# A change to a kernel

A Trainium2 kernel in raw Bass. Each change is traced through the code before it is run; then its result is given, and at the end why.

## The inputs

From the reference program:

~~~python
D_MODEL = 1024
BATCH = 1
SEQ = 1024
DEPTH = 1
HEAD_DIM = 64
BLOCK = 128
WINDOW = 128
A_Q_HEADS = 8
A_KV_HEADS = 2
A_GROUP = A_Q_HEADS // A_KV_HEADS
B_HEADS = 8
N_BRANCHES = 2
ROPE_THETA = 10000.0
RMS_EPS = 1e-6
_ffn_raw = (8 * D_MODEL + 2) // 3
D_FF = ((_ffn_raw + 255) // 256) * 256
A_Q_W = A_Q_HEADS * HEAD_DIM
A_KV_W = A_KV_HEADS * HEAD_DIM
B_W = B_HEADS * HEAD_DIM
GATE_W = N_BRANCHES * D_MODEL
IN_SPLITS = [A_Q_W, A_KV_W, A_KV_W, B_W, B_W, B_W, B_HEADS, GATE_W]
IN_OFFSETS = list(np.cumsum(IN_SPLITS)[:-1])
IN_W = int(sum(IN_SPLITS))
N_ADA = 6
kernel_name = "hybrid_swa_sink_fox_gated_block"
_drawn_inputs = setup_inputs
def setup_inputs(seed: int = 0) -> dict:
    key = jax.random.key(seed)
    ks = jax.random.split(key, 20)
    f32 = jnp.float32
    nrm = lambda k, shape, s: jax.random.normal(k, shape, f32) * s
    x = nrm(ks[0], (BATCH, SEQ, D_MODEL), 1.0)
    c = nrm(ks[1], (BATCH, D_MODEL), 1.0)
    positions = jnp.broadcast_to(jnp.arange(SEQ, dtype=jnp.int32), (BATCH, SEQ))
    w_ada = nrm(ks[2], (DEPTH, D_MODEL, N_ADA * D_MODEL), 0.5 * D_MODEL ** -0.5)
    b_ada = nrm(ks[3], (DEPTH, N_ADA * D_MODEL), 0.01)
    g_pre_mix = 1.0 + nrm(ks[4], (DEPTH, D_MODEL), 0.05)
    g_post_mix = 1.0 + nrm(ks[5], (DEPTH, D_MODEL), 0.05)
    w_in = nrm(ks[6], (DEPTH, D_MODEL, IN_W), D_MODEL ** -0.5)
    b_f = 1.0 + nrm(ks[7], (DEPTH, B_HEADS), 0.1)
    sinks = nrm(ks[8], (DEPTH, A_Q_HEADS), 0.5)
    w_branch_a = nrm(ks[9], (DEPTH, A_Q_W, D_MODEL), A_Q_W ** -0.5)
    w_branch_b = nrm(ks[10], (DEPTH, B_W, D_MODEL), B_W ** -0.5)
    w_out = nrm(ks[11], (DEPTH, D_MODEL, D_MODEL), D_MODEL ** -0.5)
    g_pre_ffn = 1.0 + nrm(ks[12], (DEPTH, D_MODEL), 0.05)
    g_post_ffn = 1.0 + nrm(ks[13], (DEPTH, D_MODEL), 0.05)
    w_ffn_in = nrm(ks[14], (DEPTH, D_MODEL, 2 * D_FF), D_MODEL ** -0.5)
    w_ffn_out = nrm(ks[15], (DEPTH, D_FF, D_MODEL), D_FF ** -0.5)
    return {"x": x, "c": c, "positions": positions, "w_ada": w_ada, "b_ada": b_ada,
            "g_pre_mix": g_pre_mix, "g_post_mix": g_post_mix, "w_in": w_in, "b_f": b_f,
            "sinks": sinks, "w_branch_a": w_branch_a, "w_branch_b": w_branch_b,
            "w_out": w_out, "g_pre_ffn": g_pre_ffn, "g_post_ffn": g_post_ffn,
            "w_ffn_in": w_ffn_in, "w_ffn_out": w_ffn_out}
def setup_inputs(seed=0):
    import zlib
    import numpy as np
    out = dict(_drawn_inputs(seed))
    spreads = {}
    factors = {'b_ada': 3.299, 'b_f': 4.09, 'sinks': 8.0, 'g_post_ffn': 2.702}
    for name, (base, spread) in spreads.items():
        noise = np.random.default_rng([zlib.crc32(name.encode()), seed]).standard_normal(out[name].shape)
        drawn = base * np.exp(spread * noise) if base else spread * noise
        out[name] = __import__('jax').numpy.asarray(drawn.astype(out[name].dtype))
    for name, factor in factors.items():
        out[name] = (out[name] * factor).astype(out[name].dtype)
    return out
~~~

## The kernel

This version passes the check below. Parts that the changes do not touch are left out, as marked.

~~~python
from contextlib import ExitStack
import math
import concourse.bass as bass
from concourse import mybir
F32 = mybir.dt.float32
F32R = mybir.dt.float32r
BF16 = mybir.dt.bfloat16
I32 = mybir.dt.int32
ALU = mybir.AluOpType
ACT = mybir.ActivationFunctionType
P = 128
HALF = 64
NT = 512
# ... lines 14 to 19 left out
BR_BANK = (4, 5, 6, 3)
TERMS = ((0, 0), (0, 1), (1, 0))
def hybrid_layer(nc, x, c, positions, w_ada, b_ada, g_pre_mix, g_post_mix, w_in, b_f, sinks,
                 w_branch_a, w_branch_b, w_out, g_pre_ffn, g_post_ffn, w_ffn_in, w_ffn_out,
                 inv_freq, out):
    S, D = x.shape[1], x.shape[2]
    NTOK = S // P
    KD = D // P
    CH = S // NT
    FT = w_ffn_out.shape[1] // P
    DFF = FT * P
    HD = HALF
    A_Q, A_KV, B_H = sinks.shape[1], 2, b_f.shape[1]
# ... lines 33 to 35 left out
    C_QB = C_VA + A_KV * HD
    C_KB = C_QB + B_H * HD
    C_VB = C_KB + B_H * HD
    C_F = C_VB + B_H * HD
    C_G = C_F + B_H
    VB_W, VA_W = B_H * HD, A_KV * HD
    WV = VB_W + B_H + VA_W
    SM = 1.0 / math.sqrt(HD)
    assert (S, D, HD, VB_W, A_Q, B_H) == (1024, 1024, 64, 512, 8, 8)
    oT_dram = nc.dram_tensor("oT_dram", (8, P, S), F32, kind="Internal").ap()
# ... lines 46 to 48 left out
    KB = 1024
    def at(name, off, shape, dt=F32):
        return nc.alloc_sbuf_tensor_at(name, shape, dt, offset=base + off)
# ... lines 52 to 61 left out
    ones = small("ones", [P, P])
# ... lines 63 to 65 left out
    pcols = small("pcols", [P, 88])
# ... lines 67 to 83 left out
    credit = small("credit", [P, 8])
# ... lines 85 to 92 left out
    R0 = W0 + 24 * KB
    R_SIZE = nc.sbuf_usable_end - base - R0
    assert R_SIZE >= int(128.5 * KB), R_SIZE
    act_hl = [at(f"act_{s}", H0 + i * 32 * KB, [P, KD, S], F32R) for i, s in enumerate(("hi", "lo"))]
    wraw = at("wraw", W0, [P, 2, KD, P])
    w_hl = [at(f"w_{s}", W0 + (1 + i) * 8 * KB, [P, 2, KD, P], F32R) for i, s in enumerate(("hi", "lo"))]
    CS = 72 * KB + 8 * KD * WV
# ... lines 100 to 124 left out
    row_at = [107 * KB, CS + 8 * KB, 104 * KB, 108 * KB, 85 * KB, 79 * KB, 72 * KB, 32 * KB]
    s_row = [at(f"s_row{i}", R0 + o, [P, 2, (i + 1) * P]) for i, o in enumerate(row_at)]
    rope_at = (R0 + CS + 8 * KB, R0 + 100 * KB)
    rope_ab = [[at(f"rope_{s}{n}", o + 2 * i * KB, [P, NT]) for i, s in enumerate("ab")] for n, o in enumerate(rope_at)]
    ostage = [at(f"ostage{i}", R0 + CS + (12 + 2 * i) * KB, [P, NT]) for i in range(2)]
# ... lines 130 to 149 stand in the diff
    SLOTS = 6
    HELD = 3
    w2_at = [R0 + 96 * KB, W0, W0 + 12 * KB, H0, H0 + 12 * KB, H0 + 24 * KB]
    ah_at = [R0 + CS + 8 * KB] + [o + 8 * KB for o in w2_at[1:]]
    w2_hl = [[at(f"w2_{s}{n}", o + 4 * i * KB, [P, D], F32R) for i, s in enumerate(("hi", "lo"))]
             for n, o in enumerate(w2_at)]
# ... lines 156 to 160 left out
    A_T, B_P = 2 * NTOK, 4
    NG = 2 * A_T + B_P * 3 * NTOK
    N_S = A_T + B_P * NTOK
    def step0(pb):
        return 2 * A_T + 3 * NTOK * pb
# ... lines 166 to 170 left out
    o_step = [2 * t + 1 for t in range(A_T)]
# ... lines 172 to 188 left out
    def group_cols(gp):
        is_a, _, g, _, kb = group_parts(gp)
        if is_a:
            return 2 * P if g == 0 else NT
        return P * (4 * g + 4 - max(4 * g, kb))
    def stored(u):
        return u if u < A_T else A_T + (u - A_T) // 2
    UNIT_PAIR = {0: 0, 2: 1, 3: 2, 4: 3}
    chunks = [(n, ch) for n in range(5) for ch in range(CH)]
# ... lines 198 to 204 stand in the diff
        return 1 if j >= 14 and (j - 14) % 4 == 1 else 7
    def chunk_dst(j):
        n, ch = chunks[j]
        cols = slice(ch * NT, (ch + 1) * NT)
# ... lines 209 to 212 left out
        return [a[:, cols] for a in (kb_hl, qb_hl)[(n - 5) % 2][(n - 5) // 2 % 2]]
    def rope_slot(j):
        return 1 if j >= 2 and j % 2 == 0 else 0
    fills = {8: ([-4], -3), 9: ([-2], -1), 10: (list(range(8)), 11), 11: ([12, 13, 14, 15], 16),
             12: ([17, 18, 19, 20], 21), 13: ([22, 23, 24, 25], 26)}
# ... lines 218 to 223 stand in the diff
        for s, gp in enumerate(steps):
            mm_at[gp].append((j, 3 * KD * s // len(steps), 3 * KD * (s + 1) // len(steps)))
# ... lines 226 to 233 stand in the diff
    N_ADA = 4 * KD
    def h_bank(g):
        return g % 4 if g < 2 * KD else 2 + g % 2
# ... lines 237 to 241 left out
    def free_slot(eng, m):
        half, j = divmod(m - SLOTS, FT)
        if j < FT - HELD:
            eng.wait_ge(slot_used, (FT - HELD) * half + j + 1)
        else:
            eng.wait_ge(z_ready, 4 * half + 4)
# ... lines 248 to 252 left out
    with ExitStack() as ctx:
        PS = ctx.enter_context(nc.psum_tensor("PS", [P, 8, NT], F32))
        def sem(name):
            return ctx.enter_context(nc.semaphore(name))
# ... lines 257 to 259 left out
        ada2_in = [sem("ada2_in0"), sem("ada2_in1")]
        wv_in = [sem(f"wv_in{k}") for k in range(KD)]
        w_in_s = [sem("w_in_s0"), sem("w_in_s1")]
# ... lines 263 to 265 left out
        ada_used, ada_taken, acc_ready = sem("ada_used"), sem("ada_taken"), sem("acc_ready")
        ada_prod = sem("ada_prod")
# ... lines 268 to 275 left out
        w_hi_ok, w_split = sem("w_hi_ok"), sem("w_split")
        proj_ready, proj_hi, proj_taken = sem("proj_ready"), sem("proj_hi"), sem("proj_taken")
        rope_sum, rope_hi, rope_done = sem("rope_sum"), sem("rope_hi"), sem("rope_done")
        s_ready, s_taken, p_ready, norm_ok = sem("s_ready"), sem("s_taken"), sem("p_ready"), sem("norm_ok")
        grp_ready, grp_hi, grp_lo = sem("grp_ready"), sem("grp_hi"), sem("grp_lo")
# ... lines 281 to 287 stand in the diff
        wo_hi_ok, wo_split, m_hi_ok, m_split = sem("wo_hi_ok"), sem("wo_split"), sem("m_hi_ok"), sem("m_split")
        gcol_ok, diag_ok, grow_ready, grow_ok = sem("gcol_ok"), sem("diag_ok"), sem("grow_ready"), sem("grow_ok")
# ... lines 290 to 303 left out
        w_in_v = w_in[0].rearrange("(k p) n -> p k n", p=P)
        w_ada_v = w_ada[0].rearrange("(k p) n -> p k n", p=P)
        w_out_v = w_out[0].rearrange("(k p) n -> k p n", p=P)
        w_a_v = w_branch_a[0].rearrange("(f g d) n -> f d g n", f=2, d=HD)
        w_b_v = w_branch_b[0].rearrange("(k p) n -> p k n", p=P)
# ... lines 309 to 312 left out
        UNIT = 48
        @block.sync
        def _(sp):
# ... lines 316 to 337 left out
            def load_unit(n):
# ... lines 339 to 342 left out
                elif n < 5:
                    for f, col in enumerate((C_QA + UNIT_PAIR[n] * HD, C_QA + (UNIT_PAIR[n] + 4) * HD)):
                        sp.dma_start(wraw[:, n % 2, :, f * HD:(f + 1) * HD],
                                     w_in_v[:, :, col:col + HD]).then_inc(w_in_s[n % 2], 16 + 16 * f)
                else:
                    col = (C_KB, C_QB)[(n - 5) % 2] + (n - 5) // 2 * P
                    sp.dma_start(wraw[:, n % 2], w_in_v[:, :, col:col + P]).then_inc(w_in_s[n % 2], UNIT)
            def load_forget(pb):
                if pb == 0:
                    sp.wait_ge(cum_taken, CH)
                    sp.dma_start(ncum_dram, ncum[:, :]).then_inc(cum_out, 16)
                    sp.wait_ge(cum_out, 16)
                    sp.wait_ge(proj_taken, N_ROPE)
                else:
                    sp.wait_ge(s_taken, A_T + NTOK * pb)
# ... lines 358 to 362 left out
                load_unit(n)
            load_forget(1)
# ... lines 365 to 401 stand in the diff
                sp.wait_ge(x1_ok, t + 1)
                sp.dma_start(x1_dram[t], x1[:, t % 2]).then_inc(x1_out[t % 2], 16)
                if t + 2 < NTOK:
                    sp.dma_start(xr[:, t % 2], x_v[t + 2]).then_inc(xr_in[t % 2], 16)
            with sp.Fori(0, FT - 1) as it:
                for j in range(2):
                    n = N_FF + 2 + j
                    sp.wait_ge(w_split, it * 2 + (n - 1))
                    sp.dma_start(wraw[:, n % 2], w_fi_v[:, :, bass.ds(it * P + (P + j * DFF), P)])\
                        .then_inc(w_in_s[n % 2], UNIT)
            sp.wait_ge(xn_ok, 2 + NTOK)
            for m in range(DOWN):
# ... lines 414 to 416 left out
                if m == 1:
                    sp.wait_ge(ff_ready, 4 * FT)
                    for i in range(2):
                        sp.wait_ge(x1_out[i], 16 * (NTOK // 2))
# ... lines 421 to 433 left out
        def _(pool):
# ... lines 435 to 462 left out
            def split_unit(slot, loads, n, att=False):
                pool.wait_ge(w_in_s[slot], loads)
                if not att:
                    take_wait()
                pool.tensor_copy(w_hl[0][:, slot], wraw[:, slot]).then_inc(w_hi_ok, 1)
                pool.wait_ge(w_hi_ok, n + 1)
# ... lines 469 to 477 stand in the diff
                pool.wait_ge(proj_taken, j + 1)
                pool.tensor_tensor(a[:, :], a[:, :], b[:, :], ALU.add).then_inc(rope_sum, 1)
                pool.wait_ge(rope_sum, j + 1)
                pool.tensor_copy(hi, a[:, :]).then_inc(rope_hi, 1)
                pool.wait_ge(rope_hi, j + 1)
                pool.tensor_tensor(lo, a[:, :], hi.bitcast(F32), ALU.subtract).then_inc(rope_done, 1)
# ... lines 484 to 500 left out
            for gp in range(-4, NG):
                for r in range(N_S):
                    if s_step[r] + 2 == gp:
                        normalise(r)
                for j in evac_at[gp]:
                    if j < N_ROPE:
# ... lines 507 to 526 stand in the diff
                cols = slice(half * NT, (half + 1) * NT)
                pool.wait_ge(h_tmp, g + 1)
                pool.tensor_tensor(act_hl[1][:, k, cols], htmp2[:, g % 2], act_hl[0][:, k, cols].bitcast(F32), ALU.subtract)\
# ... lines 530 to 539 left out
            for m in range(DOWN):
                n = m % SLOTS
                cols = slice(NT * (m // FT), NT * (m // FT) + NT)
                pool.wait_ge(ah_hi_ok, m + 1)
                pool.tensor_tensor(ah_hl[n][1][:, :], act_ff[:, m % FT, cols], ah_hl[n][0][:, :].bitcast(F32),
                                   ALU.subtract).then_inc(ah_split, 1)
# ... lines 546 to 549 left out
        def _(act):
# ... lines 551 to 562 left out
            def h_hi_part(g, scale, shift):
                act.wait_ge(xt_ready, g + 1)
                k, half = g % KD, g // KD % 2
# ... lines 566 to 632 left out
            def out_send(u):
                if u < A_T:
                    a, i = u // NTOK, u % NTOK
                    act.wait_ge(o_taken, u + 1)
                    act.dma_start(oT_dram[2 * a:2 * a + 2, :, i * P:(i + 1) * P].rearrange("l p n -> p l n"),
                                  ostage[u % 2][:, 0:2 * P].rearrange("p (l n) -> p l n", l=2)).then_inc(o_out[u % 2], 16)
                elif u % 2 == 1:
                    st = stored(u)
                    pb, g = (st - A_T) // 2, (st - A_T) % 2
                    act.wait_ge(o_taken, u + 1)
                    act.dma_start(oT_dram[4 + pb, :, g * NT:(g + 1) * NT], ostage[st % 2][:, :]).then_inc(o_out[st % 2], 16)
# ... lines 644 to 647 left out
            for gp in range(-4, NG + 2):
                if 0 <= gp < NG:
                    group_hi(gp)
                for u, at_step in enumerate(o_step):
# ... lines 652 to 658 stand in the diff
                for r in range(N_S):
                    if s_step[r] + 1 == gp:
                        exps(r)
# ... lines 662 to 694 stand in the diff
                for hb in range(2):
                    act.wait_ge(grow_ready, 2 * i + hb + 1)
                    nc.scalar.activation(grow[:, i, hb * NT:(hb + 1) * NT], PS[:, 6 + hb], ACT.Copy).then_inc(grow_ok, 1)
            def y_squares(t):
# ... lines 699 to 702 left out
                else:
                    act.wait_ge(m_split, 2 * KD)
# ... lines 705 to 736 left out
            def down_hi(m):
                n = m % SLOTS
                cols = slice(NT * (m // FT), NT * (m // FT) + NT)
# ... lines 740 to 766 left out
        def _(dve):
            step = [0]
            def link(ins):
# ... lines 770 to 781 stand in the diff
                nc.vector.tensor_scalar(var[:, cols], ssq[:, cols], 1.0 / D, EPS, ALU.mult, ALU.add).then_inc(var_ok, 1)
                dve.wait_ge(rms_ok, half + 1)
                nc.vector.reciprocal(rstd[:, cols], rms[:, cols]).then_inc(rstd_ok, 1)
            dve.wait_ge(bc_in, 64)
            link(nc.vector.tensor_scalar(nsink[:, :], sinkb[:, :], -1.0, None, ALU.mult))
            dve.wait_ge(prow_ready, 1)
            nc.vector.tensor_copy(pcols[:, :], PS[:, 5, 0:88]).then_inc(pcols_ok, 1)
            dve.wait_ge(pcols_ok, 1)
            for j in range(4):
                dve.wait_ge(ada_in[j % 2], 16 * (j // 2 + 1))
                if j >= 2:
                    dve.wait_ge(ada_used, j - 1)
# ... lines 794 to 808 left out
            def h_lo_part(g, scale, shift, tmp):
                k, half = g % KD, g // KD % 2
# ... lines 811 to 814 left out
                cols = slice(half * NT, (half + 1) * NT)
# ... lines 816 to 835 left out
            def rope_products(j):
                bank, ch = chunk_bank(j), chunks[j][1]
                cols = slice(ch * NT, (ch + 1) * NT)
# ... lines 839 to 864 left out
            def score_stat(r):
                is_a, a, i = score_parts(r)
                src = banks(r)
# ... lines 868 to 912 left out
            def out_add(u):
# ... lines 914 to 918 left out
                else:
                    half = slice(0, HALF) if u % 2 == 0 else slice(HALF, P)
# ... lines 921 to 961 left out
            for gp in range(-4, NG + 1):
                if 0 <= gp < NG:
                    group_lo(gp)
                for u, at_step in enumerate(o_step):
                    if at_step + 1 == gp:
                        out_add(u)
# ... lines 968 to 974 stand in the diff
                for r in range(N_S):
                    if s_step[r] + 2 == gp:
                        denominator(r)
# ... lines 978 to 1019 stand in the diff
            nc.vector.tensor_tensor(gm_col[:, KD:2 * KD], adac[:, 5 * KD:6 * KD], pcols[:, 10 * KD:11 * KD], ALU.mult)
            link(nc.vector.scalar_tensor_tensor(out=a_ffn[:, :], in0=adac[:, 4 * KD:5 * KD], scalar=1.0,
                                                in1=pcols[:, 9 * KD:10 * KD], op0=ALU.add, op1=ALU.mult))
# ... lines 1023 to 1030 left out
            def residual(t):
                b = y_bank(t)
                dve.wait_ge(y_sq, t + 1)
                nc.vector.tensor_scalar(var[:, 8 + t:9 + t], ssq[:, 8 + t:9 + t], 1.0 / D, EPS, ALU.mult, ALU.add).then_inc(y_var, 1)
# ... lines 1035 to 1099 left out
        def _(pe):
            def product(out_ap, lhs, rhs, first, last):
                for i, (a, b) in enumerate(TERMS):
                    ins = nc.tensor.matmul(out_ap, lhs[a], rhs[b], start=first and i == 0, stop=last and i == 2)
                return ins
# ... lines 1105 to 1127 left out
            def values(t):
                cols = slice(t * P, (t + 1) * P)
# ... lines 1130 to 1150 left out
            def project(j, first, end):
                n, ch = chunks[j]
                bank = chunk_bank(j)
                if first == 0:
                    pe.wait_ge(w_split, n + 1)
                    if j == 0:
                        pe.wait_ge(h_lo, 2 * KD)
                    elif j in (5, 6):
                        pe.wait_ge(v_taken, 2 * NTOK)
                    elif j == 7:
                        pe.wait_ge(cum_taken, CH)
                    elif 8 <= j < 10:
                        pe.wait_ge(proj_taken, j - 3)
                    elif j == 10:
# ... lines 1165 to 1170 stand in the diff
                    k, (a, b) = m // 3, TERMS[m % 3]
                    ins = nc.tensor.matmul(PS[:, bank], w_hl[a][:, n % 2, k], act_hl[b][:, k, ch * NT:(ch + 1) * NT],
                                           start=(m == 0), stop=(m == 3 * KD - 1))
                if end == 3 * KD:
                    ins.then_inc(proj_ready, 1)
            def cumulate(cc):
                if cc == 0:
                    pe.wait_ge(nlf_ok, 1)
                    pe.wait_ge(v_taken, 2 * NTOK)
# ... lines 1180 to 1249 left out
            def times_v(gp):
# ... lines 1251 to 1260 left out
                if is_a:
                    v = [va_hl[:, max(g - 1, 0) + b, h] for b in range(1 if g == 0 else 2)]
                    c0, m = 2 * P * h, 2 * P
                    first, last = True, True
                else:
                    v = [vb_hl[:, kb, 2 * pb + h]]
                    c0, m = NT - n, n
                    first, last = kb == 0, kb == 4 * g + 3
                for b, vv in enumerate(v):
                    both = vv.rearrange("p a d -> p (a d)")
                    cols = slice(b * m, (b + 1) * m)
# ... lines 1272 to 1286 left out
            for gp in range(-4, NG):
# ... lines 1288 to 1293 left out
                if gp < 0:
                    for r in range(N_S):
                        if s_step[r] == gp:
                            scores(r)
                if 0 <= gp + 1 < NG:
# ... lines 1299 to 1355 stand in the diff
                    pe.wait_ge(diag_ok, r + 1)
                    if r >= 2:
                        pe.wait_ge(grow_ok, r - 1)
                    nc.tensor.matmul(PS[:, 6 + r % 2], ones[:, :], diag[:, :, :].rearrange("p a n -> p (a n)"),
                                     start=True, stop=True).then_inc(grow_ready, 1)
            pe.wait_ge(m_split, 2 * KD)
# ... lines 1362 to 1443 left out
def _inverse_frequencies():
    import numpy as np
    half = np.arange(0, 64, 2, dtype=np.float32) / np.float32(64)
# ... lines 1447 to 1463 left out
~~~

## The check

Each version is built for the chip and then run in the instruction-level simulator with its race detector on. The run must end, and the outputs must be finite and agree with the reference within bounds. A version can fail by a data race, a semaphore race, a deadlock, NaN or inf, wrong values, a read of memory that it has not written, or a refusal by the build. The simulator fills memory that was never written with NaN and refuses most reads of bytes that still belong to an earlier tile. The race detector takes semaphore waits and drains, with what follows from them, as order. Queue order serves between TensorE's matmuls and transposes, except in the row-tile case below; on another engine it does not order a compute instruction's write after an earlier compute instruction's read, whatever the distance. It also counts as data races, when nothing orders them, two engines on one PSUM bank and 32-partition quadrant, reads included; two matmuls from different row tiles of one tiling mode into one bank and quadrant; and two Pool instructions in which different Q7 cores both read or both write the same 16 partitions, the cores being counted from each operand's start partition. A wait on an engine's compute instruction covers its earlier compute instructions. Most reads of SBUF or PSUM bytes last written under another tensor's name are refused, padding included.

## Change 1, to the kernel above

~~~diff
--- before.py
+++ after.py
@@ -130,20 +130,27 @@
     fg = [at(f"fg{i}", R0 + 104 * KB + 256 * i, [P, NTOK, B_H]) for i in range(7)]
     absz, ez, onep, lnp, corr, nlf, pref = fg
     ncum = at("ncum", R0 + 106 * KB, [B_H, S])
-    ob_hl = [at(f"ob_{s}", R0 + 32 * i * KB, [P, KD, S], F32R) for i, s in enumerate(("hi", "lo"))]
-    merged = at("merged", R0 + 64 * KB, [P, KD, S])
-    sg = at("sg", R0 + 96 * KB, [P, 4, NT])
+    oa_raw = at("oa_raw", R0 + 40 * KB, [P, 4, S])
+    oa_hl = [at("oa_hi", R0 + 56 * KB, [P, 4, S], F32R), at("oa_lo", R0 + 40 * KB, [P, 4, S], F32R)]
+    ob_raw = at("ob_raw", R0 + 16 * KB, [P, 4, S])
+    ob_hl = [at("ob_hi", R0, [P, 4, S], F32R), at("ob_lo", R0 + 16 * KB, [P, 4, S], F32R)]
+    merged = at("merged", R0 + 72 * KB, [P, KD, S])
+    sg = at("sg", R0 + CS, [P, 4, NT])
     adaraw = at("adaraw", R0 + CS - 8 * KB, [P, 2, KD, P])
-    ada_acc2 = at("ada_acc2", R0 + CS, [P, 2, P])
+    ACC = 6
+    ada_acc2 = at("ada_acc2", R0 + 32 * KB, [P, ACC, P])
     grow = at("grow", R0 + CS, [P, 2, D])
     woraw = at("woraw", R0 + CS + 8 * KB, [P, 2, D])
-    xr = at("xr", R0 + 64 * KB, [P, 2, D])
+    wo_at = [R0 + (40 + 8 * k) * KB for k in range(4)] + [R0 + 8 * k * KB for k in range(4)]
+    wo_hl = [[at(f"wo_{s}{k}", o + 4 * i * KB, [P, D], F32R) for i, s in enumerate(("hi", "lo"))]
+             for k, o in enumerate(wo_at)]
+    xr = at("xr", R0 + CS + 8 * KB, [P, 2, D])
     x1 = at("x1", R0 + 72 * KB, [P, 2, D])
     xn = at("xn", R0 + 80 * KB, [P, 4, D])
     htmp2 = at("htmp2", R0 + 96 * KB, [P, 2, NT])
     junk2 = at("junk2", R0 + 100 * KB, [P, D])
-    junk_x = at("junk_x", R0 + CS + 8 * KB, [P, D])
-    diag = at("diag", R0 + 96 * KB, [P, 4, P])
+    junk_x = at("junk_x", R0 + CS - 8 * KB, [P, D])
+    diag = at("diag", R0 + 36 * KB, [P, 4, P])
     act_ff = at("act_ff", R0, [P, FT, S])
     sl = at("sl", R0 + CS - 8 * KB, [P, 4, NT])
     w2raw = at("w2raw", R0 + 88 * KB, [P, 2, D])
@@ -198,7 +205,9 @@
     for pb in range(B_P):
         chunks += [(5 + 2 * pb, 0), (6 + 2 * pb, 0), (5 + 2 * pb, 1), (6 + 2 * pb, 1)]
     N_ROPE = 10
-    last_chunk = {n: max(j for j, c in enumerate(chunks) if c[0] == n) for n in range(13)}
+    N_PROJ = len(chunks)
+    chunks += [(13, 0), (13, 1), (14, 0), (14, 1)]
+    last_chunk = {n: max(j for j, c in enumerate(chunks) if c[0] == n) for n in range(15)}
     def chunk_bank(j):
         if j < 10:
             return (0, 1, 2, 3, 4, 5, 6, 7, 4, 5)[j]
@@ -218,6 +227,8 @@
     for pb in range(B_P - 1):
         for nth, (start, steps, gap) in enumerate(((0, 5, 5), (5, 6, 11), (11, 6, 17), (18, 5, 23))):
             fills[14 + 4 * pb + nth] = ([step0(pb) + start + i for i in range(steps)], step0(pb) + gap)
+    for nth, (start, steps, gap) in enumerate(((0, 6, 6), (6, 6, 12), (12, 6, 18), (19, 5, 24))):
+        fills[N_PROJ + nth] = ([step0(B_P - 1) + start + i for i in range(steps)], step0(B_P - 1) + gap)
     mm_at = {gp: [] for gp in range(-4, NG)}
     evac_at = {gp: [] for gp in range(-4, NG + 3)}
     for j, (steps, gap) in fills.items():
@@ -226,8 +237,14 @@
         evac_at[gap].append(j)
     split_at = {gp: [] for gp in range(-4, NG + 3)}
     split_at[5].append(6)
-    for n in range(7, 13):
+    for n in range(7, 16):
         split_at[fills[last_chunk[n - 2]][1]].append(n)
+    oa_step = {step0(B_P - 1) + k: f for f, k in enumerate((7, 9, 11, 14))}
+    ADA_Q = (2, 4, 5, 5, 4, 4, 4, 4)
+    def ada_blocks(q):
+        return range(sum(ADA_Q[:q]), sum(ADA_Q[:q + 1]))
+    def gates_of(q):
+        return 4 * (q - 1)
     N_ATT = 13
     N_BR = 3 * KD
     N_FF = N_ATT + N_BR
@@ -281,7 +298,9 @@
         pv_done, o_half, o_taken, rden_ok = sem("pv_done"), sem("o_half"), sem("o_taken"), sem("rden_ok")
         o_out = [sem(f"o_out{i}") for i in range(2)]
         dve_step, pool_step, act_step = sem("dve_step"), sem("pool_step"), sem("act_step")
+        oa_in, oa_hi_ok, oa_split = sem("oa_in"), sem("oa_hi_ok"), sem("oa_split")
         ob_in, ob_hi_ok, ob_split = sem("ob_in"), sem("ob_hi_ok"), sem("ob_split")
+        wo_early = sem("wo_early")
         g_ready, g_done = sem("g_ready"), sem("g_done")
         br_ready, br_taken, merged_ok = sem("br_ready"), sem("br_taken"), sem("merged_ok")
         wo_in = [sem("wo_in0"), sem("wo_in1")]
@@ -365,37 +384,74 @@
             for n in range(11, 13):
                 load_unit(n)
             load_forget(2)
+            def load_gate_unit(n):
+                q, r = divmod(n - N_ATT, 3)
+                slot, col = n % 2, (q % 4) * 2 * P
+                sp.wait_ge(w_split, n - 1)
+                if r < 2:
+                    c0 = C_G + (q // 4) * D + col + r * P
+                    sp.dma_start(wraw[:, slot], w_in_v[:, :, c0:c0 + P]).then_inc(w_in_s[slot], UNIT)
+                elif q < 4:
+                    for f in range(2):
+                        sp.dma_start(wraw[f * HD:(f + 1) * HD, slot].rearrange("p (g m) n -> p g (m n)", m=2),
+                                     w_a_v[f, :, :, col:col + 2 * P]).then_inc(w_in_s[slot], 16 + 16 * f)
+                else:
+                    sp.dma_start(wraw[:, slot].rearrange("p (g m) n -> p g (m n)", m=2), w_b_v[:, :, col:col + 2 * P])\
+                        .then_inc(w_in_s[slot], UNIT)
+            def load_ada(a):
+                if a >= 2:
+                    sp.wait_ge(acc_ready, 4 + a - 1)
+                c0 = 2 * D + a * P
+                sp.dma_start(adaraw[:, a % 2], w_ada_v[:, :, c0:c0 + P]).then_inc(ada2_in[a % 2], 16)
+            def load_wo(k):
+                if k >= 2:
+                    sp.wait_ge(*((wo_early, k - 1) if k < 6 else (wo_split, k - 5)))
+                sp.dma_start(woraw[:, k % 2], w_out_v[k]).then_inc(wo_in[k % 2], 16)
+            load_gate_unit(13)
+            load_gate_unit(14)
             load_forget(3)
+            sp.wait_ge(s_ready, N_S - NTOK)
+            for i in range(2):
+                sp.wait_ge(o_out[i], 16 * (A_T // 2))
+            for f in range(4):
+                sp.dma_start(oa_raw[:, f], oT_dram[f]).then_inc(oa_in, 16)
+            load_gate_unit(15)
             sp.wait_ge(grp_ready, step0(3) + 8)
-            with sp.Fori(1, KD // 2 + 1) as it:
-                for mm in range(2):
-                    col = it * (2 * P) + (mm - 2) * P
-                    for j in range(3):
-                        n = N_ATT + 3 * mm + j
-                        src = w_in_v[:, :, bass.ds(col + (C_G + j * D), P)] if j < 2 else None
-                        sp.wait_ge(w_split, it * 6 + (n - 1 - 6))
-                        if j < 2:
-                            sp.dma_start(wraw[:, n % 2], src)\
-                                .then_inc(w_in_s[n % 2], UNIT)
-                        else:
-                            for f in range(2):
-                                sp.dma_start(wraw[f * HD:(f + 1) * HD, n % 2, 0:4, :], w_a_v[f, :, :, bass.ds(col, P)])\
-                                    .then_inc(w_in_s[n % 2], 16)
-                            sp.dma_start(wraw[:, n % 2, 4:8, :], w_b_v[:, :, bass.ds(col, P)]).then_inc(w_in_s[n % 2], 16)
-                        for q in ((0,), (1,), (2, 3))[j]:
-                            a = 4 * mm + q
-                            sp.wait_ge(acc_ready, it * 8 + (a + 3 - 8))
-                            sp.dma_start(adaraw[:, a % 2], w_ada_v[:, :, bass.ds(it * (8 * P) + (16 * P + (a - 8) * P), P)])\
-                                .then_inc(ada2_in[a % 2], 16)
-            for k in range(KD):
-                if k >= 2:
-                    sp.wait_ge(wo_split, k - 1)
-                sp.dma_start(woraw[:, k % 2], w_out_v[k]).then_inc(wo_in[k % 2], 16)
+            load_ada(0)
+            load_ada(1)
+            load_gate_unit(16)
+            load_gate_unit(17)
+            sp.wait_ge(pv_done, NG)
+            for i in range(2):
+                sp.wait_ge(o_out[i], 16 * 12)
+            for f in range(4):
+                sp.dma_start(ob_raw[:, f], oT_dram[4 + f]).then_inc(ob_in, 16)
+            for q in range(8):
+                new = [a + 2 for a in ada_blocks(q) if a + 2 < N_ADA]
+                if 0 < q < 7:
+                    load_gate_unit(16 + 3 * q)
+                for a in new[:3]:
+                    load_ada(a)
+                if 0 < q < 7:
+                    load_gate_unit(17 + 3 * q)
+                for a in new[3:]:
+                    load_ada(a)
+                if q < 7:
+                    load_gate_unit(18 + 3 * q)
+                if q == 4:
+                    load_wo(0)
+                    load_wo(1)
+                elif q > 5:
+                    load_wo(q - 4)
+            load_wo(4)
+            load_wo(5)
             for n in (N_FF, N_FF + 1):
                 sp.wait_ge(w_split, n - 1)
                 col = (n - N_FF) * DFF
                 sp.dma_start(wraw[:, n % 2], w_fi_v[:, :, col:col + P]).then_inc(w_in_s[n % 2], UNIT)
-            sp.wait_ge(m_split, 2 * KD)
+            load_wo(6)
+            load_wo(7)
+            sp.wait_ge(wo_split, 4)
             for t in range(2):
                 sp.dma_start(xr[:, t], x_v[t]).then_inc(xr_in[t], 16)
             for t in range(NTOK):
@@ -469,9 +525,19 @@
                 pool.tensor_tensor(w_hl[1][:, slot], wraw[:, slot], w_hl[0][:, slot].bitcast(F32), ALU.subtract)\
                     .then_inc(w_split, 1)
             def split_att(n):
-                if n >= 2:
+                q, r = divmod(n - 2 - N_ATT, 3)
+                if n - 2 in last_chunk:
                     pool.wait_ge(proj_ready, last_chunk[n - 2] + 1)
+                elif n >= 2 and r < 2:
+                    pool.wait_ge(g_ready, gates_of(q) + 2 * r + 2)
+                elif n >= 2:
+                    pool.wait_ge(br_ready, 4 * q + 4)
                 split_unit(n % 2, UNIT * (n // 2 + 1), n, att=True)
+            def split_outputs(f, raw, hl, loaded, hi_ok, split):
+                pool.wait_ge(loaded, 16 * 4)
+                pool.tensor_copy(hl[0][:, f], raw[:, f]).then_inc(hi_ok, 1)
+                pool.wait_ge(hi_ok, f + 1)
+                pool.tensor_tensor(hl[1][:, f], raw[:, f], hl[0][:, f].bitcast(F32), ALU.subtract).then_inc(split, 1)
             def rope_chunk(j):
                 a, b = rope_ab[rope_slot(j)]
                 hi, lo = chunk_dst(j)
@@ -507,20 +573,20 @@
                         rope_chunk(j)
                 for n in split_at[gp]:
                     split_att(n)
-            pool.wait_ge(proj_ready, len(chunks))
-            with pool.Fori(0, KD // 2) as it:
-                for mm in range(2):
-                    for r in range(3):
-                        n = N_ATT + 3 * mm + r
-                        if r == 0:
-                            pool.wait_ge(g_ready, it * 8 + (4 * mm + 4))
-                        elif r == 1:
-                            pool.wait_ge(br_ready, it * 8 + (4 * mm + 4))
-                        else:
-                            pool.wait_ge(g_ready, it * 8 + (4 * mm + 6))
-                        split_unit(n % 2, it * (3 * UNIT) + UNIT * (n // 2 + 1), it * 6 + n)
-            for n, last_use in ((N_FF, g_ready), (N_FF + 1, br_ready)):
-                pool.wait_ge(last_use, 4 + 4 * KD)
+                if gp in oa_step:
+                    pool.wait_ge(s_ready, N_S)
+                    split_outputs(oa_step[gp], oa_raw, oa_hl, oa_in, oa_hi_ok, oa_split)
+            for n in range(16, N_FF):
+                split_att(n)
+                if n in (17, 20, 23, 25):
+                    split_outputs((17, 20, 23, 25).index(n), ob_raw, ob_hl, ob_in, ob_hi_ok, ob_split)
+                if n in (27, 30, 33, 36):
+                    k = (27, 30, 33, 36).index(n)
+                    pool.wait_ge(wo_hi_ok, k + 1)
+                    pool.tensor_tensor(wo_hl[k][1][:, :], woraw[:, k % 2], wo_hl[k][0][:, :].bitcast(F32), ALU.subtract)\
+                        .then_inc(wo_early, 1)
+            for n, last_use, count in ((N_FF, g_ready, gates_of(8)), (N_FF + 1, br_ready, 32)):
+                pool.wait_ge(last_use, count)
                 split_unit(n % 2, UNIT * (n // 2 + 1), n)
             for g in range(2 * KD, 4 * KD):
                 k, half = g % KD, g // KD % 2
@@ -652,7 +718,11 @@
                     if at_step + 1 == gp:
                         out_half(u)
                 for j in evac_at[gp]:
-                    if j >= N_ROPE:
+                    if j >= N_PROJ:
+                        act.wait_ge(proj_ready, j + 1)
+                        act.wait_ge(s_taken, N_S)
+                        nc.scalar.activation(sg[:, j - N_PROJ], PS[:, chunk_bank(j)], ACT.Sigmoid).then_inc(g_done, 1)
+                    elif j >= N_ROPE:
                         act.wait_ge(proj_ready, j + 1)
                         act.wait_ge(s_ready, (8, 16, 24, 32)[(j - N_ROPE) // 4])
                         nc.scalar.activation(chunk_dst(j)[0], PS[:, chunk_bank(j)], ACT.Copy).then_inc(proj_hi, 1)
@@ -662,33 +732,33 @@
                 for u, at_step in enumerate(o_step):
                     if at_step + 2 == gp:
                         out_send(u)
-            act.wait_ge(pv_done, NG)
-            for i in range(2):
-                act.wait_ge(o_out[i], 16 * 12)
-            for p in range(8):
-                act.dma_start(merged[:, p, :], oT_dram[p]).then_inc(ob_in, 16)
-            def gate(m4, m2, j):
-                act.wait_ge(g_ready, m4 + (j + 5))
-                act.wait_ge(merged_ok, m2 + (j % 2 + 1))
+            def gate(q, j):
+                act.wait_ge(g_ready, gates_of(q) + j + 1)
+                act.wait_ge(*((br_taken, 4 * (q - 1) + j + 1) if q < 5 else (merged_ok, 4 * (q - 5) + j + 1)))
                 nc.scalar.activation(sg[:, j], PS[:, j], ACT.Sigmoid).then_inc(g_done, 1)
-            def outputs_hi(p):
-                nc.scalar.activation(ob_hl[0][:, p], merged[:, p], ACT.Copy).then_inc(ob_hi_ok, 1)
-            act.wait_ge(ob_in, 16 * 8)
-            for p in range(8):
-                outputs_hi(p)
-            with act.Fori(0, KD // 2) as it:
-                for mm in range(2):
-                    for j in range(4):
-                        gate(it * 8 + 4 * mm, it * 4 + 2 * mm, j)
+            def wo_hi(k):
+                act.wait_ge(wo_in[k % 2], 16 * (k // 2 + 1))
+                nc.scalar.activation(wo_hl[k][0][:, :], woraw[:, k % 2], ACT.Copy).then_inc(wo_hi_ok, 1)
             def merged_hi(k, half):
                 cols = slice(half * NT, (half + 1) * NT)
+                act.wait_ge(merged_ok, 2 * k + half + 1)
                 nc.scalar.activation(act_hl[0][:, k, cols], merged[:, k, cols], ACT.Copy).then_inc(m_hi_ok, 1)
-            act.wait_ge(br_ready, 4 + 4 * KD)
-            act.wait_ge(merged_ok, 2 + 2 * KD)
-            for k in range(KD):
-                act.wait_ge(wo_in[k % 2], 16 * (k // 2 + 1))
-                nc.scalar.activation(ob_hl[0][:, k], woraw[:, k % 2], ACT.Copy).then_inc(wo_hi_ok, 1)
+            for q in range(1, 8):
+                for j in range(4):
+                    gate(q, j)
+                if q == 4:
+                    act.wait_ge(br_ready, 16)
+                if q >= 4:
+                    wo_hi(q - 4)
+            for k in range(6):
                 merged_hi(k, 0)
+            act.wait_ge(br_ready, 32)
+            wo_hi(4)
+            merged_hi(6, 0)
+            wo_hi(5)
+            merged_hi(7, 0)
+            wo_hi(6)
+            wo_hi(7)
             for k in range(KD):
                 merged_hi(k, 1)
             for i in range(2):
@@ -770,12 +840,7 @@
                 step[0] += 1
                 ins.then_inc(dve_step, 1)
                 dve.wait_ge(dve_step, step[0])
-            nc.vector.memset(credit[:, 0:1], 0.0).then_inc(merged_ok, 2)
             nc.vector.memset(credit[:, 1:2], 0.0).then_inc(ff_ok, 4)
-            nc.vector.memset(credit[:, 2:3], 0.0).then_inc(br_taken, 4)
-            nc.vector.memset(credit[:, 5:6], 0.0).then_inc(g_ready, 4)
-            nc.vector.memset(credit[:, 6:7], 0.0).then_inc(br_ready, 4)
-            nc.vector.memset(credit[:, 7:8], 0.0).then_inc(g_done, 4)
             def norm_rows(half):
                 cols = slice(4 * half, 4 * half + 4)
                 dve.wait_ge(ssq_ok, 4 * half + 4)
@@ -968,7 +1033,7 @@
                 for j in evac_at[gp]:
                     if j < N_ROPE:
                         rope_products(j)
-                    else:
+                    elif j < N_PROJ:
                         dve.wait_ge(proj_hi, j - N_ROPE + 1)
                         hi, lo = chunk_dst(j)
                         nc.vector.tensor_tensor(lo, PS[:, chunk_bank(j)], hi.bitcast(F32), ALU.subtract).then_inc(proj_taken, 1)
@@ -978,42 +1043,53 @@
                 for r in range(N_S):
                     if s_step[r] == gp:
                         score_stat(r)
-            for p in range(8):
-                dve.wait_ge(ob_hi_ok, p + 1)
-                nc.vector.tensor_tensor(ob_hl[1][:, p], merged[:, p], ob_hl[0][:, p].bitcast(F32), ALU.subtract)\
-                    .then_inc(ob_split, 1)
-            with dve.Fori(0, KD // 2) as it:
-                for mm in range(2):
-                    for j in range(4):
-                        a = 4 * mm + j
-                        dve.wait_ge(ada2_in[a % 2], it * 64 + 16 * (a // 2 + 1))
-                        nc.vector.tensor_tensor(adaraw[:, a % 2], adaraw[:, a % 2],
-                                                pcols[:, 0:KD].unsqueeze(2).broadcast_to([P, KD, P]), ALU.mult)\
-                            .then_inc(ada_prod, 1)
-                        dve.wait_ge(ada_prod, it * 8 + (a + 1))
-                        dve.wait_ge(ada_used, it * 8 + (a + 3))
-                        nc.vector.tensor_reduce(out=ada_acc2[:, a % 2], in_=adaraw[:, a % 2].rearrange("p k n -> p n k"),
-                                                op=ALU.add, axis=mybir.AxisListType.X).then_inc(acc_ready, 1)
-                    for j in range(4):
-                        dve.wait_ge(g_done, it * 8 + (4 * mm + j + 5))
-                        dve.wait_ge(br_ready, it * 8 + (4 * mm + j + 5))
-                        nc.vector.tensor_tensor(sg[:, j], PS[:, BR_BANK[j]], sg[:, j], ALU.mult).then_inc(br_taken, 1)
-                    for ch in range(CH):
-                        dve.wait_ge(br_taken, it * 8 + (4 * mm + ch + 7))
-                        nc.vector.tensor_tensor(merged[:, bass.ds(it * 2 + mm, 1), ch * NT:(ch + 1) * NT]
-                                                .rearrange("p a n -> p (a n)"), sg[:, ch], sg[:, 2 + ch], ALU.add)\
-                            .then_inc(merged_ok, 1)
+            def ada_block(a):
+                dve.wait_ge(ada2_in[a % 2], 16 * (a // 2 + 1))
+                nc.vector.tensor_tensor(adaraw[:, a % 2], adaraw[:, a % 2],
+                                        pcols[:, 0:KD].unsqueeze(2).broadcast_to([P, KD, P]), ALU.mult).then_inc(ada_prod, 1)
+                dve.wait_ge(ada_prod, a + 1)
+                if a >= ACC:
+                    dve.wait_ge(ada_used, 4 + a - ACC + 1)
+                nc.vector.tensor_reduce(out=ada_acc2[:, a % ACC], in_=adaraw[:, a % 2].rearrange("p k n -> p n k"),
+                                        op=ALU.add, axis=mybir.AxisListType.X).then_inc(acc_ready, 1)
+            def branch_out(q, j):
+                k, cols = 2 * (q % 4) + j // 2, slice((j % 2) * NT, (j % 2 + 1) * NT)
+                dve.wait_ge(g_done, 4 * q + j + 1)
+                dve.wait_ge(br_ready, 4 * q + j + 1)
+                if q < 4:
+                    nc.vector.tensor_tensor(merged[:, k, cols], PS[:, BR_BANK[j]], sg[:, j], ALU.mult).then_inc(br_taken, 1)
+                else:
+                    nc.vector.tensor_tensor(sg[:, j], PS[:, BR_BANK[j]], sg[:, j], ALU.mult).then_inc(br_taken, 1)
+                    dve.wait_ge(br_taken, 4 * q + j + 1)
+                    nc.vector.tensor_tensor(merged[:, k, cols], merged[:, k, cols], sg[:, j], ALU.add).then_inc(merged_ok, 1)
             def merged_lo(k, half):
                 cols = slice(half * NT, (half + 1) * NT)
                 dve.wait_ge(m_hi_ok, half * KD + k + 1)
                 nc.vector.tensor_tensor(act_hl[1][:, k, cols], merged[:, k, cols], act_hl[0][:, k, cols].bitcast(F32),
                                         ALU.subtract).then_inc(m_split, 1)
-            dve.wait_ge(merged_ok, 2 + 2 * KD)
-            for k in range(KD):
+            def wo_lo(k):
                 dve.wait_ge(wo_hi_ok, k + 1)
-                nc.vector.tensor_tensor(ob_hl[1][:, k], woraw[:, k % 2], ob_hl[0][:, k].bitcast(F32), ALU.subtract)\
+                nc.vector.tensor_tensor(wo_hl[k][1][:, :], woraw[:, k % 2], wo_hl[k][0][:, :].bitcast(F32), ALU.subtract)\
                     .then_inc(wo_split, 1)
-                merged_lo(k, 0)
+            for j in range(4):
+                branch_out(0, j)
+            for q in range(8):
+                for a in ada_blocks(q):
+                    ada_block(a)
+                if q == 7:
+                    for k in range(4):
+                        merged_lo(k, 0)
+                if q > 0:
+                    for j in range(4):
+                        branch_out(q, j)
+            wo_lo(4)
+            merged_lo(4, 0)
+            merged_lo(5, 0)
+            wo_lo(5)
+            merged_lo(6, 0)
+            wo_lo(6)
+            merged_lo(7, 0)
+            wo_lo(7)
             dve.wait_ge(ada_used, 4 + N_ADA)
             link(nc.vector.tensor_tensor(adac[:, 2 * KD:6 * KD], PS[:, 7, 0:N_ADA], pcols[:, 3 * KD:7 * KD], ALU.add))
             nc.vector.tensor_tensor(gm_col[:, 0:KD], adac[:, 2 * KD:3 * KD], pcols[:, 8 * KD:9 * KD], ALU.mult)
@@ -1165,6 +1241,8 @@
                         pe.wait_ge(proj_taken, 8)
                     elif j > 10 and chunk_bank(j) == 1:
                         pe.wait_ge(s_taken, A_T + NTOK * ((j - 14) // 4 + 1))
+                    elif j > N_PROJ:
+                        pe.wait_ge(g_done, 1 if j == N_PROJ + 2 else 3)
                     elif j > 10:
                         pe.wait_ge(proj_taken, j - 1 if chunk_bank(j - 1) == 1 else j)
                 for m in range(first, end):
@@ -1299,57 +1377,59 @@
                     transpose_p(gp + 1)
                 if gp >= 0:
                     times_v(gp)
-            pe.wait_ge(proj_taken, len(chunks))
-            pe.wait_ge(s_taken, N_S)
-            pe.wait_ge(o_taken, len(o_step))
-            pe.wait_ge(grp_lo, NG)
-            with pe.Fori(0, KD // 2) as it:
-                for mm in range(2):
-                    for r in range(3):
-                        n = N_ATT + 3 * mm + r
-                        pe.wait_ge(w_split, it * 6 + (n + 1))
-                        if r < 2:
-                            for ch in range(CH):
-                                j = 2 * r + ch
-                                if j < 3:
-                                    pe.wait_ge(g_done, it * 8 + (4 * mm + j + 1))
-                                else:
-                                    pe.wait_ge(br_taken, it * 8 + (4 * mm + 4))
-                                for k in range(KD):
-                                    ins = product(PS[:, j], [w[:, n % 2, k] for w in w_hl],
-                                                  [a[:, k, ch * NT:(ch + 1) * NT] for a in act_hl], k == 0, k == KD - 1)
-                                ins.then_inc(g_ready, 1)
-                        else:
-                            pe.wait_ge(ob_split, 8)
-                            for j in range(4):
-                                ch = j % 2
-                                if j < 3:
-                                    pe.wait_ge(br_taken, it * 8 + (4 * mm + j + 1))
-                                else:
-                                    pe.wait_ge(g_done, it * 8 + (4 * mm + 8))
-                                for kk in range(4):
-                                    k = 4 * (j // 2) + kk
-                                    ins = product(PS[:, BR_BANK[j]], [w[:, n % 2, k] for w in w_hl],
-                                                  [a[:, k, ch * NT:(ch + 1) * NT] for a in ob_hl], kk == 0, kk == 3)
-                                ins.then_inc(br_ready, 1)
-                        for q in ((), (0, 1), (2, 3))[r]:
-                            a = 4 * mm + q
-                            pe.wait_ge(acc_ready, it * 8 + (a + 5))
-                            nc.tensor.matmul(PS[:, 7, bass.ds(it * 8 + a, 1)], ada_acc2[:, a % 2], ones[:, 0:1],
-                                             start=True, stop=True).then_inc(ada_used, 1)
+            def gates(q):
+                for j in range(4):
+                    n, ch = N_ATT + 3 * q + j // 2, j % 2
+                    pe.wait_ge(w_split, n + 1)
+                    pe.wait_ge(*((g_done, gates_of(q) + j + 1) if j < 3 else (br_taken, 4 * q)))
+                    for k in range(KD):
+                        ins = product(PS[:, j], [w[:, n % 2, k] for w in w_hl],
+                                      [a[:, k, ch * NT:(ch + 1) * NT] for a in act_hl], k == 0, k == KD - 1)
+                    ins.then_inc(g_ready, 1)
+            def branch(q):
+                n = N_ATT + 3 * q + 2
+                pe.wait_ge(w_split, n + 1)
+                pe.wait_ge(oa_split if q < 4 else ob_split, 4)
+                if q == 0:
+                    pe.wait_ge(proj_taken, N_PROJ)
+                    pe.wait_ge(s_taken, N_S)
+                    pe.wait_ge(o_taken, len(o_step))
+                    pe.wait_ge(grp_lo, NG)
+                for j in range(4):
+                    if j == 3:
+                        pe.wait_ge(g_done, 4 * q + 4)
+                    elif q > 0:
+                        pe.wait_ge(br_taken, 4 * (q - 1) + j + 1)
+                    for kk in range(4):
+                        ins = product(PS[:, BR_BANK[j]], [w[:, n % 2, 2 * kk + j // 2] for w in w_hl],
+                                      [o[:, kk, (j % 2) * NT:(j % 2 + 1) * NT] for o in (oa_hl if q < 4 else ob_hl)],
+                                      kk == 0, kk == 3)
+                    ins.then_inc(br_ready, 1)
+            def ada_sum(a):
+                pe.wait_ge(acc_ready, 4 + a + 1)
+                nc.tensor.matmul(PS[:, 7, a:a + 1], ada_acc2[:, a % ACC], ones[:, 0:1], start=True, stop=True)\
+                    .then_inc(ada_used, 1)
+            for q in range(8):
+                if q > 0:
+                    gates(q)
+                branch(q)
+                if q > 0:
+                    for a in (*(ada_blocks(0) if q == 1 else ()), *ada_blocks(q)):
+                        ada_sum(a)
             def out_proj(t, k):
                 b = y_bank(t)
                 for hb in range(2):
                     ins = product(PS[:, b + hb], [a[:, k, t * P:(t + 1) * P] for a in act_hl],
-                                  [w[:, k, hb * NT:(hb + 1) * NT] for w in ob_hl], k == 0, k == KD - 1)
+                                  [w[:, hb * NT:(hb + 1) * NT] for w in wo_hl[k]], k == 0, k == KD - 1)
                 if k == KD - 1:
                     ins.then_inc(y_ready, 1)
-            pe.wait_ge(g_done, 4 + 4 * KD)
-            pe.wait_ge(br_taken, 4 + 4 * KD)
+            pe.wait_ge(g_done, 32)
             for k in range(KD):
-                pe.wait_ge(wo_split, k + 1)
+                pe.wait_ge(*((wo_early, k + 1) if k < 4 else (wo_split, k - 3)))
                 pe.wait_ge(m_split, k + 1)
-                for t in range(3):
+                for t in (0, 2, 1):
+                    if k == 0 and t > 0:
+                        pe.wait_ge(br_taken, 30 if t == 2 else 32)
                     out_proj(t, k)
                 if k >= 4:
                     r = k - 4
~~~

### Trace

1. The diff, hunk by hunk.
 - Layout: oa_raw/oa_lo at R0+40K, oa_hi at 56K, ob_hi at 0, ob_raw/ob_lo at 16K, merged at 72K, sg at CS, ada_acc2 (six slots) at 32K, wo_hl over 40–72K and 0–32K, xr over woraw, junk_x, diag at 36K.
 - Chunks: four gate chunks 26–29 (units 13, 14), their fills, split_at to unit 15, oa_step, ADA_Q.
 - Semaphores: oa_in, oa_hi_ok, oa_split, wo_early are new.
 - SP: unrolled load_gate_unit, load_ada, load_wo, plus oa/ob loads.
 - Pool: split_att extended, split_outputs, a unit loop 16..36 with four wo lo splits.
 - Act: sigmoids for chunks 26–29, gates, wo_hi, merged_hi.
 - DVE: credits dropped, ada_block, branch_out, wo_lo, merged_lo.
 - PE: waits for chunks 28 and 29, gates, branch, ada_sum, out_proj order.

2. Layout. CS = 72K + 8·8·648 = 112.5K. sg is 112.5–120.5K, woraw 120.5–128.5K, within the asserted 128.5K. oa_lo covers oa_raw's bytes: `hl[1][:, f], raw[:, f], hl[0][:, f]` writes slice f in place after hi_ok f+1, and later trips read other slices of raw, so no read finds another name's bytes. Apart from `s_row7` at 32K, the owners of 0–72K during attention are in lines left out.

3. Gate chunks. N_PROJ = 10+16 = 26. chunk_bank gives 26→7, 27→1, 28→7, 29→7. Can chunk 28 overwrite bank 7 before its sigmoid? PE waits g_done 1 (chunk 26 evacuated); chunk 29 waits g_done 3 (28 evacuated). Chunk 27 has bank 1 and waits s_taken 16+8·4 = 48 = N_S. Chunk 26 waits proj_taken 26. All meet the intended increment. The last gap is step0(3)+24 = NG, and Act's loop runs to NG+1, so chunk 29 is evacuated.

4. Gate counts without credits. gates_of(q) = 4(q-1), since q=0 goes through proj_ready. PE gates(1) needs g_done 1, 2, 3 and br_taken 4; gate(q, j) needs g_ready 4(q-1)+j+1. For q=1, j=0: g_ready 1, br_taken 1, which branch_out(0, 0) gives. At q=5 the second wait is merged_ok j+1, given by branch_out(4, j). At q=7: merged_ok 9..12, from branch_out(6). Bank 3 is shared by gate 3 and branch 3: the branch waits g_done 4q+4, and the next gate waits br_taken 4(q+1). Closed.

5. Ada. ADA_Q sums to 32 = N_ADA. ada_block(6) waits ada_used 5, which is ada_sum(0), after branch(1) on PE; branch(1) needs br_taken from branch_out(0), already issued on DVE. a=15 waits ada_used 14, i.e. sum 9, in PE's q=2 batch (6..10), behind only branch_out(1). load_ada(a) waits acc_ready 4+a-1, which is block a-2 finished. No cycle here.

6. Weight units. Layout: wraw viewed as (g m) n puts tile 2g+m at 128-column half m; branch uses `2 * kk + j // 2`, merged uses k = 2(q%4)+j//2, so they agree. split_att(15) waits proj_ready 28, split_att(17) waits br_ready 4, split_att(18) waits g_ready 2. Each frees the w_hl slot just used. load_gate_unit(n) waits w_split n-1, meaning unit n-2 has been split and its raw slot is free.

7. Output weights: who waits on whom? SP's q loop at q=4 issues, in order, load_gate_unit(28), three load_ada, load_gate_unit(29), the rest of the ada loads, load_gate_unit(18+12 = 30), and only then `load_wo(0)` and `load_wo(1)`. Act: gates of q=4, then br_ready 16, then wo_hi(0), which waits `wo_in[0]` ≥ 16. Pool: `for n in range(16, N_FF)` does split_att(n) and, at n=27, `pool.wait_ge(wo_hi_ok, k + 1)` with k=0.

8. Is Pool's wait at n=27 satisfiable? Unit n's split raises w_split to n+1: the passing code's own PE wait for unit n is `w_split, n + 1`. After split_att(27) w_split is 28.
 SP:
 - unit 28 waits w_split 27: met.
 - unit 29 waits 28: met after split 27.
 - unit 30 waits 29, so it needs split_att(28).
 Pool issues split_att(28) only after its n=27 block, which waits wo_hi_ok 1. That needs Act's wo_hi(0), which needs load_wo(0), which stands behind unit 30's wait on SP. The cycle is Pool → Act → SP → Pool.

9. Does anything break that cycle? split_outputs increments oa_split and ob_split, and the wo lo pass increments wo_early, so none of them adds to w_split. The only printed DMA into woraw is in load_wo, and k=0 has no earlier call: `if q == 4` sits after `if q < 7: load_gate_unit(18 + 3 * q)`. Nothing but wo_hi(k) raises wo_hi_ok. A queue runs its instructions in order, so SP cannot pass its semaphore wait to reach load_wo(0), nor Pool its own. The cycle holds.

10. Is the point reached? Split 27 waits n-2 = 25, giving q=4, r=0: g_ready 12+2 = 14, from gates(4) j=1. That needs unit 25, split earlier, and g_done 14, from gate(4, 1) of the previous round's numbering: g_done 4·3+2, i.e. gate(3, 1). Act reaches that with br_taken 10, from branch_out(2). All upstream. So Pool arrives at n=27 and stops there, on every schedule.

11. Remaining places. wo_hl 0–3 overwrite oa after br_ready 16; 4–7 overwrite ob after br_ready 32; xr waits wo_split 4, covering woraw's last reads. The three match their readers. Whether x1 is ordered behind merged's second-half reads rests partly on left-out lines of y_squares and residual.

12. Forecast. No printed space or name fault precedes the q=4 round. The one certain fault is the closed chain at unit 27: SP held at w_split 29, Pool at wo_hi_ok 1, Act at wo_in[0] 16. PE and DVE then starve for unit 28 and later. The run is expected to stop without ending.

Verdict before the run: it deadlocks (chance of passing: 4 in 100).

### Result

The version deadlocked.

~~~text
DeadlockException: Deadlock detected!
simulate(): machine quiescent with 8 timeline(s) still parked — deadlock:
  Core 0: SP waits for PL, PL waits for ACT, ACT waits for SP.
  The program has branches, so an instruction said to be still to come may never run.
  Core 0: SP is stuck at I-388 (DMACopy, kernel.py:399): w_split (Sem151) is 28 and must be >= 29. PL I-1076 (TensorTensor, kernel.py:525) would add 1, but comes 3 instructions after I-1071, where PL is stuck; 14 more instructions would add to it.
  Core 0: PL is stuck at I-1071 (TensorTensor, kernel.py:586): wo_hi_ok (Sem188) is 0 and must be >= 1. ACT I-2414 (Activation, kernel.py:741) would add 1, but ACT is stuck at it; 7 more instructions would add to it.
  Core 0: ACT is stuck at I-2414 (Activation, kernel.py:741): wo_in0 (Sem186) is 0 and must be >= 16. SP I-389 (DMACopy, kernel.py:409) would add 16, but comes 1 instruction after I-388, where SP is stuck; 3 more instructions would add to it.
  Core 0: PE is stuck at I-8552 (EventSemaphore, just before kernel.py:1179): w_split (Sem151) is 28 and must be >= 29. PL I-1076 (TensorTensor, kernel.py:525) would add 1, but comes 3 instructions after I-1071, where PL is stuck; 14 more instructions would add to it.
  Core 0: DVE is stuck at I-4197 (TensorTensor, kernel.py:1048): ada2_in0 (Sem106) is 176 and must be >= 192. SP I-394 (DMACopy, kernel.py:405) would add 16, but comes 4 instructions after I-388, where SP is stuck; 4 more instructions would add to it.
~~~

## Trying a fix

Step 8 found it: SP I-388 needs `w_split` 29 (is 28), Pool I-1071 `wo_hi_ok` 1 (is 0), Act I-2414 `wo_in0` 16 (is 0). `load_wo(2)` behind unit 36 repeats it at n=33. Both loads must precede each round's last unit; Pool's order can stay.

~~~diff
--- before.py
+++ after.py
@@ -437,6 +437,4 @@
                 for a in new[3:]:
                     load_ada(a)
-                if q < 7:
-                    load_gate_unit(18 + 3 * q)
                 if q == 4:
                     load_wo(0)
@@ -444,4 +442,6 @@
                 elif q > 5:
                     load_wo(q - 4)
+                if q < 7:
+                    load_gate_unit(18 + 3 * q)
             load_wo(4)
             load_wo(5)
~~~

Units 29 and 35 need only splits 27 and 33, which precede Pool's waits, so SP reaches `load_wo(0)` and `load_wo(2)`; `wo_early` 1 is then available. `woraw` is still loaded after `pv_done` and `o_out`, and no count changes. The risk is the tail that the deadlock hid: `x1` and `xn` over `merged`, and left-out readers of the reused bytes. Those orders look likely to hold. Chance of passing: 74 in 100.

The patched version passed the check.

The run confirms that both cycles are open and that the tail left in doubt, `x1` and `xn` over `merged`, which rested on left-out lines, passes; the patched version was not run on a chip. This is a cure: the same transfers remain, and only the `load_wo` calls of the q=4 and q=6 trips move, each ahead of one gate unit. "Both loads must precede each round's last unit" is too strong: by the code, Pool's blocks at n=27 and n=33 could move behind splits 28 and 34 instead, untested; those at n=30 and n=36 could stay.

## Why change 1 failed

The rule is in the code: each queue stops at its own wait, so a wait can never be met when its increment lies behind a queue that is itself stopped for this one. Before the change SP issued no `woraw` load until its unit loop had ended, and Pool took no part in splitting the output weights. The Trainium skill page on debugging hangs lists unsatisfiable semaphore waits as a cause of hangs, so a chip would hang likewise (not run).

The trace in hindsight. The forecast was right, and steps 7 to 10 decided it. One phrase is false: step 12, "PE and DVE then starve for unit 28". PE does wait for unit 28, but DVE waits for ada block 22, which SP loads in its q=5 trip. The trace left unmentioned the later cycle of the same kind, at Pool n=33, which the first stop hid and no run showed on its own.

To carry over. When a change adds or moves waits, or the instructions that meet them, follow each such wait back through the issue order of every queue involved, checking that no increment needed for it stands behind a wait that can be met only after this one, and repeat this for each later trip.
